# A change to a kernel

A Trainium2 kernel in Tile. Each change is traced through the code before it is run; then its result is given, and at the end why.

## The inputs

From the reference program:

~~~python
D_MODEL = 1024
BATCH = 1
SEQ = 512
DEPTH = 1
DEC_BATCH = 8
DEC_SEQ = 4
PAST_LEN = 4096
PAGE_SIZE = 128
D_RNN = D_MODEL
N_LRU_BLOCKS = 8
LRU_BLOCK = D_RNN // N_LRU_BLOCKS
CONV_LRU = 4
LRU_C = 8.0
N_HEADS = 8
N_KV = 2
HEAD_DIM = D_MODEL // N_HEADS
WINDOW = 128
N_BUCKETS = 32
MAX_EXACT = N_BUCKETS // 2
MAX_DISTANCE = 128
D_FF = 4 * D_MODEL
CONV_FF = 3
EPS = 1e-6
Q_COLS = N_HEADS * HEAD_DIM
KV_COLS = N_KV * HEAD_DIM
IN_COLS = D_RNN + Q_COLS + 2 * KV_COLS + 2 * D_MODEL
kernel_name = "hawk_swa_sink_convffn_step"
_drawn_inputs = setup_inputs
def setup_inputs(seed: int = 0) -> dict:
    key = jax.random.key(seed)
    ks = jax.random.split(key, 32)
    nrm = lambda k, shape, s: s * jax.random.normal(k, shape, jnp.float32)
    u = jax.random.uniform(ks[20], (DEPTH, D_RNN), jnp.float32, 0.9, 0.999)
    sa = u ** (1.0 / LRU_C)
    return {
        "x_prompt": nrm(ks[0], (BATCH, SEQ, D_MODEL), 1.0),
        "x_sample": nrm(ks[1], (DEC_BATCH, DEC_SEQ, D_MODEL), 1.0),
        "state_lru_h": nrm(ks[2], (DEPTH, DEC_BATCH, D_RNN), 0.5),
        "state_lru_conv": nrm(ks[3], (DEPTH, DEC_BATCH, CONV_LRU - 1, D_RNN), 1.0),
        "cache_win_k": nrm(ks[4], (DEPTH, DEC_BATCH, WINDOW, N_KV, HEAD_DIM), 1.0),
        "cache_win_v": nrm(ks[5], (DEPTH, DEC_BATCH, WINDOW, N_KV, HEAD_DIM), 1.0),
        "state_ffn_conv": nrm(ks[6], (DEPTH, DEC_BATCH, CONV_FF - 1, 2 * D_FF), 1.0),
        "norm_mix_pre": 1.0 + nrm(ks[7], (DEPTH, D_MODEL), 0.05),
        "norm_mix_post": 1.0 + nrm(ks[8], (DEPTH, D_MODEL), 0.05),
        "norm_ffn_pre": 1.0 + nrm(ks[9], (DEPTH, D_MODEL), 0.05),
        "norm_ffn_post": 1.0 + nrm(ks[10], (DEPTH, D_MODEL), 0.05),
        "w_in": nrm(ks[11], (DEPTH, D_MODEL, IN_COLS), D_MODEL ** -0.5),
        "conv_lru_w": nrm(ks[12], (DEPTH, CONV_LRU, D_RNN), CONV_LRU ** -0.5),
        "conv_lru_b": nrm(ks[13], (DEPTH, D_RNN), 0.01),
        "lru_wr": nrm(ks[14], (DEPTH, N_LRU_BLOCKS, LRU_BLOCK, LRU_BLOCK), LRU_BLOCK ** -0.5),
        "lru_br": nrm(ks[15], (DEPTH, D_RNN), 0.1),
        "lru_wi": nrm(ks[16], (DEPTH, N_LRU_BLOCKS, LRU_BLOCK, LRU_BLOCK), LRU_BLOCK ** -0.5),
        "lru_bi": nrm(ks[17], (DEPTH, D_RNN), 0.1),
        "lru_lambda": jnp.log(sa) - jnp.log1p(-sa),
        "w_lru_o": nrm(ks[18], (DEPTH, D_RNN, D_MODEL), D_RNN ** -0.5),
        "w_attn_o": nrm(ks[19], (DEPTH, Q_COLS, D_MODEL), Q_COLS ** -0.5),
        "w_out": nrm(ks[21], (DEPTH, D_MODEL, D_MODEL), D_MODEL ** -0.5),
        "attn_sink": nrm(ks[22], (DEPTH, N_HEADS), 1.0),
        "rel_bias": nrm(ks[23], (N_BUCKETS, N_HEADS), 0.5),
        "w_up": nrm(ks[24], (DEPTH, D_MODEL, 2 * D_FF), D_MODEL ** -0.5),
        "ffn_conv_w": nrm(ks[25], (DEPTH, CONV_FF, 2 * D_FF), CONV_FF ** -0.5),
        "ffn_conv_b": nrm(ks[26], (DEPTH, 2 * D_FF), 0.01),
        "w_down": nrm(ks[27], (DEPTH, D_FF, D_MODEL), D_FF ** -0.5),
    }
def setup_inputs(seed=0):
    import zlib
    import numpy as np
    out = dict(_drawn_inputs(seed))
    spreads = {}
    factors = {'ffn_conv_b': 6.958}
    for name, (base, spread) in spreads.items():
        noise = np.random.default_rng([zlib.crc32(name.encode()), seed]).standard_normal(out[name].shape)
        drawn = base * np.exp(spread * noise) if base else spread * noise
        out[name] = __import__('jax').numpy.asarray(drawn.astype(out[name].dtype))
    for name, factor in factors.items():
        out[name] = (out[name] * factor).astype(out[name].dtype)
    return out
~~~

## The kernel

This version passes the check below. Parts that the changes do not touch are left out, as marked.

~~~python
import math
from contextlib import ExitStack
import numpy as np
import concourse.bass as bass
import concourse.tile as tile
from concourse import mybir
from concourse.masks import make_identity
from concourse._compat import with_exitstack
F32 = mybir.dt.float32
F32R = mybir.dt.float32r
AF = mybir.ActivationFunctionType
ALU = mybir.AluOpType
AX = mybir.AxisListType
P = 128
D = 1024
KD = D // P
SEQ = 512
DB = 8
DT = 4
NS = DB * DT
NT = SEQ + NS
HALF = ((0, 256), (256, NT))
HALF2 = ((0, 272), (272, NT))
HN = 272
BP = SEQ - HN
NH = 8
NKV = 2
HD = 128
WIN = 128
NBK = 32
# ... lines 31 to 33 left out
NEG = -1.0e30
EPS = 1e-6
SCALE = HD ** -0.5
SKEY = 2 * WIN + NKV * NS
# ... lines 38 to 59 left out
FB = (1.0,)
LASTS = 4
HELD = 5
TY = 1
TX = 4
DNS = 5
LAST_PLACES = {29: ('p3', 'p1', 'a22'), 30: ('p3', 'p1', 'a22'), 31: ('p1', 'a22')}
FIRST = 5
# ... lines 68 to 74 stand in the diff
def _bucket(d):
    n = np.maximum(d, 0)
    nf = np.maximum(n, 1).astype(np.float32)
    large = 16 + (np.log(nf / np.float32(16)) / np.float32(math.log(8.0)) * np.float32(16)).astype(np.int32)
    return np.where(n < 16, n, np.minimum(large, NBK - 1))
def _shape_constants():
    t = np.arange(WIN)
    ohp = np.zeros((NBK, WIN), np.float32)
    ohp[_bucket(WIN - 1 - t), t] = 1.0
    ohs = np.zeros((DT, NBK, SKEY), np.float32)
    msk = np.full((2, DB // 2, NH, DT, SKEY), NEG, np.float32)
    for tq in range(DT):
        for kv in range(NKV):
            hs = slice(4 * kv, 4 * kv + 4)
            for j in range(WIN):
                dd = tq + WIN - j
                if 0 <= dd < WIN:
                    ohs[tq, _bucket(np.array(dd)), kv * WIN + j] = 1.0
                    msk[:, :, hs, tq, kv * WIN + j] = 0.0
            for b in range(DB):
                for tk in range(DT):
                    dd = tq - tk
                    if 0 <= dd < WIN:
                        col = 2 * WIN + kv * NS + b * DT + tk
                        ohs[tq, _bucket(np.array(dd)), col] = 1.0
                        msk[b // 4, b % 4, hs, tq, col] = 0.0
    hsel = np.zeros((NH, DB // 2, NH, DT), np.float32)
    for h in range(NH):
        hsel[h, :, h, :] = 1.0
    return {
        "c_ohp": ohp,
        "c_ohs": ohs.reshape(DT * NBK, SKEY),
        "c_msk": msk.reshape(2, P, SKEY),
        "c_hsel": hsel.reshape(NH, P),
    }
@with_exitstack
def hawk_step(ctx, tc, I, O):
    nc = tc.nc
    act, dve, pool, pe = nc.scalar, nc.vector, nc.gpsimd, nc.tensor
    keep = ctx.enter_context(tc.tile_pool(name="const", bufs=1))
    sp = ctx.enter_context(tc.tile_pool(name="slots", bufs=S_BUFS))
    wp = ctx.enter_context(tc.tile_pool(name="wsplit", bufs=W_BUFS))
    tp = ctx.enter_context(tc.tile_pool(name="temps", bufs=T_BUFS))
    rp = ctx.enter_context(tc.tile_pool(name="raw", bufs=RAW_BUFS))
    smp = ctx.enter_context(tc.tile_pool(name="small", bufs=4))
    psm = ctx.enter_context(tc.tile_pool(name="psm", bufs=3, space=bass.MemoryType.PSUM))
    psx = ctx.enter_context(tc.tile_pool(name="psx", bufs=5, space=bass.MemoryType.PSUM))
# ... lines 122 to 124 left out
    cp = mixer.enter_context(tc.tile_pool(name="mixer_const", bufs=1))
    mixer.enter_context(tc.manual_schedule(engines={act.engine, dve.engine, pool.engine}))
    def S(name, dt=F32):
        return sp.tile([P, SLOT], dt, tag="s", name=name)
    def T(name, dt=F32):
        return tp.tile([P, FLAT + 4], dt, tag="t", name=name)
    def RAW(name):
        return rp.tile([P, D], F32, tag="raw", name=name)
    def PM(name):
        return psm.tile([P, 512], F32, tag="mm", name=name)
    def PX(name):
        return psx.tile([P, 512], F32, tag="aux", name=name)
    def SM(name, shape, tag="sm"):
        return smp.tile(shape, F32, tag=tag, name=name)
    def f32(ap):
        return ap.bitcast(F32)
    def mm(out, l, r, start, stop):
        pe.matmul(out, l, r, start=start, stop=stop)
    def sub(out, a, b):
        dve.tensor_tensor(out=out, in0=a, in1=b, op=ALU.subtract)
    def mul(out, a, b):
        dve.tensor_tensor(out=out, in0=a, in1=b, op=ALU.mult)
    def add(out, a, b):
# ... lines 148 to 154 stand in the diff
    def sides():
        for e in sorted((e for e in side if e[0] <= now[0]), key=lambda e: e[:2]):
            try:
                e[0] = now[0] + (next(e[2]) or 1)
            except StopIteration:
                side.remove(e)
    def tick(target=0, dt=1):
        now[0] += dt
# ... lines 163 to 171 stand in the diff
            f()
        last.clear()
# ... lines 174 to 183 stand in the diff
    def wsrc(key):
        kind = key[0]
        if kind in ("wr", "wi"):
            return I["lru_" + kind][0, 4 * key[1]:4 * key[1] + 4].rearrange("n c d -> c n d")
        w = {"in": w_in, "lo": I["w_lru_o"][0], "ao": I["w_attn_o"][0], "out": I["w_out"][0]}[kind]
        c = key[-1]
        return w[:, c * P:(c + 1) * P].rearrange("(k p) n -> p k n", p=P)
    qkv_order = (16, 18, 8, 9, 10, 11, 17, 19, 12, 13, 14, 15)
    order = [("in", c) for c in qkv_order]
    order += [("in", c) for c in range(8)]
    order += [("in", 28 + c) for c in range(5)] + [("wg", 0)] + [("in", 28 + c) for c in range(5, 8)]
    order += [("ao", c) for c in range(8)] + [("wg", 1)]
    order += [("in", 20 + c) for c in range(8)]
    order += [("lo", c) for c in range(8)]
    order += [("out", c) for c in range(8)]
    wpos = {k: i for i, k in enumerate(order)}
    in_slots = {("out", c) for c in range(3, 8)} | {("in", c) for c in qkv_order[3:FIRST]}
    wraw, wunits, wnext = {}, {}, [0]
    def wname(i):
        return "_".join(str(z) for z in order[i])
    def wload(i):
        key = order[i]
        raw = wraw[i] = rp.tile([P, KD, P], F32, tag="raw", name="raw_" + wname(i))
        if key[0] == "wg":
            for z, nme in enumerate(("lru_wr", "lru_wi")):
                nc.sync.dma_start(out=raw[:, 4 * z:4 * z + 4, :],
                                  in_=I[nme][0, 4 * key[1]:4 * key[1] + 4].rearrange("n c d -> c n d"))
        else:
            nc.sync.dma_start(out=raw, in_=wsrc(key))
    def wclaim(target):
        target = min(target, 2 * len(order))
        for i in range(len(wraw), min(len(order), (target + 1) // 2 + 2)):
            if target:
                wload(i)
# ... lines 218 to 224 stand in the diff
            if order[i] in in_slots:
                t_ = S(f"w{x}{u}_{wname(i)}", F32R)[:, 0:512]
                t_ = t_.rearrange("p (k n) -> p k n", k=4)
            else:
# ... lines 229 to 235 stand in the diff
        (eng or dve).tensor_tensor(out=hl[1], in0=raw, in1=f32(hl[0]), op=ALU.subtract)
    def upto(key, a, look):
        return 2 * (wpos[key] + look) + a + 1
    class Full:
        def __init__(self, name, half=HALF):
            self.name, self.half, self.t = name, half, {}
        def alloc(self, k):
            new = S if k or self.name not in APART else (lambda nm, dt: cp.tile([P, SLOT], dt, name=nm))
            self.t[k] = (new(f"{self.name}H{k}", F32R), new(f"{self.name}L{k}", F32R))
            return self.t[k]
        def get(self, k, a, j):
            lo, hi = self.half[a]
            return self.t[k][j][:, lo:hi]
    class Pairs:
        half = HALF2
        def __init__(self, name):
            self.name, self.t = name, {}
        def get(self, k, a, j):
# ... lines 254 to 259 stand in the diff
            wh, wl = (wunits[2 * wpos[key] + k // 4][j][:, k % 4, :] for j in range(2))
            xh, xl = X.get(k, a, 0), X.get(k, a, 1)
            mm(ps[:, :n], wh, xh, k == 0, False)
            mm(ps[:, :n], wh, xl, False, False)
            mm(ps[:, :n], wl, xh, False, k == KD - 1)
    def step(key, X, a, done, target=None, look=2, quick=False):
        first_ = key == order[0] and a == 0
        ps = first_ps if first_ else PM("pm" + "_".join(str(z) for z in key) + f"_{a}")
        if first_:
            pass
        elif quick:
            mmhalf(ps, key, X, a, range(4))
            now[0] += 0.5
# ... lines 273 to 282 stand in the diff
    TOK = [(i * P, P, xp[i * P:(i + 1) * P, :]) for i in range(4)] + [(SEQ, NS, xs)]
    rows_a = cp.tile([32, P], F32, name="rows_a")
    act.dma_start(out=rows_a[0:8, :], in_=I["norm_mix_pre"].rearrange("o (k p) -> (o k) p", p=P))
    warm = keep.tile([P, 1], F32, name="warm")
    act.activation(warm, epst, AF.Sqrt)
    xt = {}
    def xload(i, halves=(0, 1)):
        t0, n, src = TOK[i]
        for z in halves:
            xt[i, z] = S(f"x{i}_{z}")
            nc.sync.dma_start(out=xt[i, z][:n, 0:512], in_=src[:, 512 * z:512 * z + 512])
    raw0 = wraw[0] = rp.tile([P, KD, P], F32, tag="raw", name="raw_" + wname(0))
    for z in range(2):
        xload(0, (z,))
# ... lines 297 to 310 stand in the diff
        nc.sync.dma_start(out=rows_a[r:r + 8, :], in_=I[nme].rearrange("o (k p) -> (o k) p", p=P))
    pv = keep.tile([P, 96], F32, name="pv")
# ... lines 313 to 319 stand in the diff
    for z in range(KEEP):
        dummy(z)
    G_PRE, G_POST, G_FPRE, G_FPOST, C_W, C_B, C_BR, C_BI, C_LAM = 0, 8, 16, 24, 32, 64, 72, 80, 88
    def newton_rstd(r, v, s_, sq):
        act.activation(s_, sq, AF.Sqrt, scale=1.0 / D, bias=epst)
        dve.tensor_scalar(v, sq, 1.0 / D, EPS, ALU.mult, ALU.add)
        dve.reciprocal(r, s_)
        mul(s_, r, r)
        stt(s_, s_, -0.5, v, ALU.mult, ALU.mult)
        stt(r, s_, 1.5, r, ALU.add, ALU.mult)
    h = Full("h")
    for k in range(KD):
        h.alloc(k)
    ss = cp.tile([P, 4, 5], F32, name="ss")
    dve.memset(ss, 1.0)
    def xsquare(i, z, on_act):
        n = TOK[i][1]
        j_, x_, o_ = T(f"jk{i}_{z}")[:n, 0:512], xt[i, z][:n, 0:512], ss[:n, z, i:i + 1]
        if on_act:
            act.activation(j_, x_, AF.Square, accum_out=o_)
        else:
            dve.scalar_tensor_tensor(out=j_, in0=x_, scalar=1.0, in1=x_, op0=ALU.mult, op1=ALU.mult, accum_out=o_)
    def xsquares(i):
        xsquare(i, 0, True)
        xsquare(i, 1, False)
# ... lines 345 to 351 left out
    def hsplit(k, a, ps):
        g = pv[:, G_PRE + k:G_PRE + k + 1]
        act.activation(h.get(k, a, 0), ps, AF.Copy, scale=g)
        stt(h.get(k, a, 1), ps, g, f32(h.get(k, a, 0)), ALU.mult, ALU.subtract)
    xsquare(0, 0, True)
    xsquare(1, 0, False)
    act.copy(pv[:, 0:8], ps0[:, 0:8])
    u0, u1 = wclaim(2)
    first_ps = PM("pm_first")
    def first_mm(k, i0, i1, start=False, stop=False):
        mm(first_ps[:, :256], wunits[k // 4][i0][:, k % 4, :], h.get(k, 0, i1), start, stop)
    ps_ta = []
    def turn_a(z):
        for kk in (2 * z, 2 * z + 1):
# ... lines 366 to 388 stand in the diff
    def keep_a(k):
        act.copy(xn[k][:, 0:256], ps_ta[k // 2][:, k % 2 * 256:k % 2 * 256 + 256])
    def keep_b(k, ps):
        (dve.tensor_copy if k % 4 > 1 else act.copy)(xn[k][:, 256:NT], ps[:, :288])
    def put_away():
# ... lines 394 to 400 stand in the diff
            ps = PX(f"ps_tb{k}")
            for i in (2, 3, 4):
                t0, n, _ = TOK[i]
                pe.transpose(ps[:, t0 - 256:t0 - 256 + n], xtile(i, k), ident[:n, :n])
            tb.append(ps)
            last.append(lambda k=k, ps=ps: hsplit(k, 1, ps[:, :288]))
        last.extend(lambda k=k, ps=tb[k]: keep_b(k, ps) for k in ks)
    def roots(i0, i1):
        dg = T(f"dg_{i0}")
        t0 = TOK[i0][0]
        spans = [(TOK[i][0] - t0, TOK[i][1], i) for i in range(i0, i1)]
        n = spans[-1][0] + spans[-1][1]
        last.append(lambda: xrstd(i0, i1))
        for o, w, i in spans:
# ... lines 415 to 425 stand in the diff
        last.extend(lambda k=k: keep_a(k) for k in range(6))
        yield
        turn_b(range(4))
        last.extend(lambda k=k: keep_a(k) for k in (6, 7))
        yield
        turn_b(range(4, KD))
        last.extend(lambda i=i: xsquares(i) for i in (3, 4))
        yield
        yield from roots(2, 5)
        dve.tensor_scalar(rq, ss[:, 1, 0:4], SCALE, None, ALU.mult)
    rows_b = cp.tile([64, P], F32, name="rows_b")
    nc.sync.dma_start(out=rows_b[0:32, :], in_=I["conv_lru_w"].rearrange("o t (k p) -> (o t k) p", p=P))
    for r, nme in ((32, "conv_lru_b"), (40, "lru_br"), (48, "lru_bi"), (56, "lru_lambda")):
        nc.sync.dma_start(out=rows_b[r:r + 8, :], in_=I[nme].rearrange("o (k p) -> (o k) p", p=P))
    fv = keep.tile([P, 256], F32, name="fv")
    rows_f = cp.tile([P, 2, P], F32, name="rows_f")
    fw = I["ffn_conv_w"].rearrange("o t (k p) -> (o t k) p", p=P)
    nc.sync.dma_start(out=rows_f[:, 0, :], in_=fw[0:128, :])
    nc.sync.dma_start(out=rows_f[0:64, 1, :], in_=fw[128:192, :])
    nc.sync.dma_start(out=rows_f[64:128, 1, :], in_=I["ffn_conv_b"].rearrange("o (k p) -> (o k) p", p=P))
    cc = cp.tile([P, 8], F32, name="cc")
    cneg = cp.tile([P, 8], F32, name="cneg")
    la = cp.tile([P, 8], F32, name="la")
    lz = cp.tile([P, 8], F32, name="lz")
    lz2 = cp.tile([P, 8], F32, name="lz2")
    st_rows = [S(f"st_rows{z}") for z in range(2)]
    for z, t_ in enumerate(st_rows):
        zs = slice(512 * z, 512 * z + 512)
        nc.sync.dma_start(out=t_[0:24, 0:512], in_=I["state_lru_conv"][0, :, :, zs].rearrange("b i d -> (b i) d"))
        nc.sync.dma_start(out=t_[24:32, 0:512], in_=I["state_lru_h"][0, :, zs])
    stT = cp.tile([P, KD, 32], F32, name="stT")
    def params():
        ps = PX("ps_rows")
        pe.transpose(ps[:, 0:32], rows_a[:, :], ident[:32, :32])
        pe.transpose(ps[:, 32:96], rows_b[:, :], ident[:64, :64])
        pe.transpose(ps[:, 128:256], rows_f[:, 0, :], ident)
        pe.transpose(ps[:, 256:384], rows_f[:, 1, :], ident)
        px = PX("ps_st")
        for k in range(KD):
            pe.transpose(px[:, k * 32:(k + 1) * 32], st_rows[k // 4][:32, (k % 4) * P:(k % 4 + 1) * P], ident[:32, :32])
# ... lines 466 to 468 left out
        dve.tensor_copy(stT, px[:, 0:256].rearrange("p (k r) -> p k r", k=KD))
# ... lines 470 to 472 left out
        act.activation(la, la, AF.Exp, scale=-1.0)
# ... lines 474 to 476 left out
        pmul = lambda o, x, y: pool.tensor_tensor(out=o, in0=x, in1=y, op=ALU.mult)
        pmul(lz, lz, la)
        pmul(lz2, lz, lz)
        pool.tensor_scalar(cc, lz2, 1.0 / 17.0, 1.0 / 15.0, ALU.mult, ALU.add)
# ... lines 481 to 484 left out
        pool.tensor_scalar(la, lam, -1.0, 0.0, ALU.mult, ALU.max)
        pool.tensor_scalar(cc, cc, 2.0, None, ALU.mult)
        pool.tensor_tensor(out=cc, in0=cc, in1=la, op=ALU.add)
        pool.tensor_scalar(cneg, cc, -8.0, None, ALU.mult)
        pool.tensor_scalar(cc, cc, 8.0, None, ALU.mult)
        yield
    sinkb = cp.tile([P, NH], F32, name="sinkb")
    nc.sync.dma_start(out=sinkb, in_=I["attn_sink"].partition_broadcast(P))
    sink8 = cp.tile([NH, 1], F32, name="sink8")
    nc.sync.dma_start(out=sink8, in_=I["attn_sink"].rearrange("o h -> h o"))
    hsel = cp.tile([NH, P], F32, name="hsel")
    nc.sync.dma_start(out=hsel, in_=I["c_hsel"])
    sinkr = cp.tile([P, 1], F32, name="sinkr")
    lt = cp.tile([P, DB // 2, NH, DT], F32, name="lt")
    pool.memset(lt, 0.0)
    rel4 = cp.tile([P, NH], F32, name="rel4")
    for t in range(DT):
        nc.sync.dma_start(out=rel4[32 * t:32 * t + 32, :], in_=I["rel_bias"])
    biasS = cp.tile([P, 2, SKEY], F32, name="biasS")
# ... lines 504 to 517 stand in the diff
            for b in range(DB // 2):
                pool.tensor_copy(lt[32 * t:32 * t + 32, b, :, t], rel4[32 * t:32 * t + 32, :])
        ohs = T("ohs")[:, 0:SKEY]
        nc.sync.dma_start(out=ohs, in_=I["c_ohs"])
        mk = []
        for g in range(2):
            m_ = T(f"mk{g}")[:, 0:SKEY]
            nc.sync.dma_start(out=m_, in_=I["c_msk"][g])
            mk.append(m_)
        yield 2
        ps = PX("ps_bs")
        mm(ps[:, 0:SKEY], lt.rearrange("p b h t -> p (b h t)"), ohs, True, True)
        mm(ps[:, 384:385], hsel, sink8, True, True)
# ... lines 531 to 535 left out
    def load_rep(hp):
        r = rscr[2 * hp:2 * hp + 2, :]
        pool.dma_start(out=rrep[hp], in_=bass.AP(r.tensor, r.offset, [[3 * WIN, 2], [0, P], [1, 3 * WIN]]))
    def load_btab(hp):
        bt = S(f"btab{hp}")[:, 0:512].rearrange("p (h j) -> p h j", h=2)
        src = rrep[hp][:, :, :]
        a = bass.AP(src.tensor, src.offset + WIN - 1, [[3 * WIN - 1, P], [3 * WIN * P, 2], [1, 2 * WIN]])
        pool.dma_start(out=bt, in_=a)
        btab[hp] = bt
    def cache_shift():
        for src, dst in (("cache_win_k", "s_win_k"), ("cache_win_v", "s_win_v")):
            act.dma_start(out=O[dst][0, :, 0:WIN - DT, :, :].rearrange("b j k d -> b (j k d)"),
                           in_=I[src][0, :, DT:WIN, :, :].rearrange("b j k d -> b (j k d)"))
        yield
    qs = cp.tile([P, DB, NH, DT], F32, name="qs")
    kn = cp.tile([P, NKV, NS], F32, name="kn")
    vn = cp.tile([P, NKV, NS], F32, name="vn")
    Q, K, V, A = Full("q"), Full("k"), Full("v"), Full("a")
    def split_ps(X, k, a, ps, extra=()):
        n = HALF[a][1] - HALF[a][0]
        act.activation(X.get(k, a, 0), ps[:, :n], AF.Copy)
        for dst, src in extra:
            act.copy(dst, src)
        sub(X.get(k, a, 1), ps[:, :n], f32(X.get(k, a, 0)))
    def scaled(dst, ps, a):
        lo, hi = HALF[a]
        mul(dst, ps[:, :hi - lo], rep[:, lo:hi])
# ... lines 563 to 568 left out
    def k_out(kv, kt):
        px = PX(f"pk{kv}")
        pe.transpose(px[:, 0:P], kt, ident)
# ... lines 572 to 576 left out
    def k_done(kv, a, ps):
        t = T(f"ks{kv}_{a}")
        scaled(t[:, 0:HALF[a][1] - HALF[a][0]], ps, a)
        if a == 0:
            K.alloc(kv)
            last.append(lambda: split_ps(K, kv, a, t))
        else:
            kt = SM(f"klast{kv}", [P, P])
            last.append(lambda: split_ps(K, kv, a, t, [(kn[:, kv, :], t[:, 256:288]), (kt, t[:, 128:256])]))
            start_at(now[0] + 2, k_out(kv, kt))
    vtmp = {}
    def v_tok(kv, v):
        px = PX(f"pv{kv}")
        for n in range(4):
            pe.transpose(px[:, n * P:(n + 1) * P], v[:, n * P:(n + 1) * P], ident)
        yield
        vh, vl = V.alloc(kv)
        act.activation(vh[:, 0:512], px, AF.Copy)
# ... lines 595 to 599 left out
    def v_done(kv, a, ps):
        lo, hi = HALF[a]
        if a == 0:
            vtmp[kv] = T(f"v{kv}")
        v = vtmp[kv]
        scaled(v[:, lo:hi], ps, a)
        if a == 1:
            act.copy(vn[:, kv, :], v[:, SEQ:NT])
            start_at(now[0] + 1, v_tok(kv, v))
    def softmax_a(s3, nh, sink, nm):
        st = SM("st_" + nm, [P, 6, 2], "st")
        mx, ng, sm, dn, ex = (st[:, z, :nh] for z in range(5))
        dve.tensor_reduce(mx, s3, AX.X, ALU.max)
        dve.tensor_tensor(out=mx, in0=mx, in1=sink, op=ALU.max)
        dve.tensor_scalar(ng, mx, -1.0, None, ALU.mult)
        sub(dn, sink, mx)
        for j in range(nh):
            act.activation(s3[:, j, :], s3[:, j, :], AF.Exp, bias=ng[:, j:j + 1], accum_out=sm[:, j:j + 1])
        act.activation(ex, dn, AF.Exp)
        return sm, ex
    def softmax_b(s3, nh, sm, ex):
# ... lines 621 to 627 stand in the diff
            mul(qs[:, :, hd, :], qs[:, :, hd, :], r)
        yield
    pvps = {}
    def attn_unit(hp, n):
        kv, np_ = hp // 2, n // 2
        nk = 1 if n == 0 else 2
        w = nk * P
        k0 = (n + 1) * P - w
        kh, kl = (K.t[kv][j][:, k0:k0 + w] for j in range(2))
        ps = PX(f"psc{hp}_{n}")
        for j in range(2):
            qh, ql = (Q.t[2 * hp + j][z][:, n * P:(n + 1) * P] for z in range(2))
            o = ps[:, j * w:(j + 1) * w]
            mm(o, qh, kh, True, False)
            mm(o, ql, kh, False, False)
            mm(o, qh, kl, False, True)
        yield
        s = T(f"s{hp}_{n}")
        s3 = s[:, 0:2 * w].rearrange("p (h j) -> p h j", h=2)
        stt(s3, ps[:, 0:2 * w].rearrange("p (h j) -> p h j", h=2), rq[:, n:n + 1], btab[hp][:, :, 2 * WIN - w:2 * WIN],
            ALU.mult, ALU.add)
        se = softmax_a(s3, 2, sinkb[:, 2 * hp:2 * hp + 2], f"{hp}_{n}")
        yield
        softmax_b(s3, 2, *se)
        yield
        pt = PX(f"pt{hp}_{n}")
        for ch in range(nk):
            for j in range(2):
                pe.transpose(pt[:, (2 * ch + j) * P:(2 * ch + j + 1) * P], s3[:, j, ch * P:(ch + 1) * P], ident)
        yield
        tH, tL = T(f"tH{hp}_{n}", F32R), T(f"tL{hp}_{n}", F32R)
        act.activation(tH[:, 0:2 * w], pt[:, 0:2 * w], AF.Copy)
        sub(tL[:, 0:2 * w], pt[:, 0:2 * w], f32(tH[:, 0:2 * w]))
        yield
        if n % 2 == 0:
            pvps[hp] = PX(f"pvp{hp}_{np_}")
        pvp = pvps[hp]
        o = pvp[:, (n % 2) * 256:(n % 2 + 1) * 256]
        for ch in range(nk):
            vh, vl = (V.t[kv][z][:, k0 + ch * P:k0 + (ch + 1) * P] for z in range(2))
            th, tl = (x[:, ch * 256:(ch + 1) * 256] for x in (tH, tL))
            mm(o, vh, th, ch == 0, False)
            mm(o, vl, th, False, False)
            mm(o, vh, tl, False, ch == nk - 1)
        if n % 2 == 1:
            yield
            for j in range(2):
                hd = 2 * hp + j
# ... lines 676 to 678 left out
                oh, ol = (A.get(hd, 0, z) if np_ == 0 else A.t[hd][z][:, 256:512] for z in range(2))
                oh, ol = (x.rearrange("p (n q) -> p n q", n=2) for x in (oh, ol))
                act.activation(oh, src, AF.Copy)
                sub(ol, src, f32(oh))
    vnt = cp.tile([NKV * NS, HD], F32, name="vnt")
    pso = [None]
    def sample_rows():
        px = PX("pkn")
        pe.transpose(px[:64, 0:P], kn.rearrange("p k n -> p (k n)"), ident)
        pe.transpose(px[:64, P:2 * P], vn.rearrange("p k n -> p (k n)"), ident)
# ... lines 689 to 692 left out
        for t_, dst in ((knt, "s_win_k"), (vnt, "s_win_v")):
# ... lines 694 to 696 left out
    def sample_attn(g):
# ... lines 698 to 705 left out
        for half in range(2):
# ... lines 707 to 713 left out
        for half in range(2):
            kt = S(f"kcT{g}{half}")
            act.activation(kt[:, 0:512], pxs[half], AF.Copy)
            kcT.append(kt)
        yield
        ps = PX(f"pss{g}")
        qg = qs[:, 4 * g:4 * g + 4, :, :].rearrange("p b h t -> p (b h t)")
        mm(ps[:, 2 * WIN:SKEY], qg, kn.rearrange("p k n -> p (k n)"), True, True)
        for b in range(4):
            mm(ps[32 * b:32 * b + 32, 0:2 * WIN], qs[:, 4 * g + b, :, :].rearrange("p h t -> p (h t)"),
               kcT[b // 2][:, (b % 2) * 256:(b % 2) * 256 + 256], True, True)
        yield
        s = T(f"ss{g}")
        stt(s[:, 0:SKEY], ps[:, 0:SKEY], SCALE, biasS[:, g, :], ALU.mult, ALU.add)
        s3 = s[:, 0:SKEY].rearrange("p (o j) -> p o j", o=1)
        se = softmax_a(s3, 1, sinkr, f"smp{g}")
        yield
        softmax_b(s3, 1, *se)
        yield
        px = PX(f"pst{g}")
        pe.transpose(px[:, 0:P], s[:, 0:P], ident)
        pe.transpose(px[:, P:2 * P], s[:, P:2 * P], ident)
        pe.transpose(px[:64, 2 * P:3 * P], s[:, 2 * P:SKEY], ident)
        yield
        pt = T(f"spt{g}")
        dve.tensor_copy(pt[:, 0:2 * P], px[:, 0:2 * P])
        dve.tensor_copy(pt[:64, 2 * P:3 * P], px[:64, 2 * P:3 * P])
        po = PX(f"pso{g}")
        mm(po[:, 0:HD], pt[:64, 2 * P:3 * P], vnt, True, False)
        for kv in range(NKV):
            for b in range(4):
                mm(po[32 * b:32 * b + 32, 0:HD], pt[:, kv * P + 32 * b:kv * P + 32 * b + 32],
                   vraw[:, b, kv * HD:(kv + 1) * HD], False, kv == NKV - 1)
        yield
        so = T(f"so{g}")[:, 0:HD]
        dve.tensor_copy(so, po[:, 0:HD])
        yield
        px = PX(f"psot{g}")
        pe.transpose(px[:, 0:P], so, ident)
        yield
        ov = px[:, 0:P].rearrange("p (b h t) -> p b h t", b=4, h=NH)
        for hd in range(NH):
            oh, ol = (A.t[hd][z][:, SEQ + 16 * g:SEQ + 16 * g + 16].rearrange("p (b t) -> p b t", b=4)
                      for z in range(2))
            act.activation(oh, ov[:, :, hd, :], AF.Copy)
            sub(ol, ov[:, :, hd, :], f32(oh))
    stage = cp.tile([P, KD, 36], F32, name="stage")
    L = Full("l", HALF2)
    xrt, xc, rg, lt_t = {}, {}, {}, {}
    def xr_done(c, a, ps):
        if a == 0:
            xr = xrt[c] = T(f"xr{c}")
            pool.memset(xr[:, 0:3], 0.0)
            pool.tensor_copy(xr[:, SEQ + 3:SEQ + 3 + 7 * DB].rearrange("p (b i) -> p b i", b=DB)[:, :, 0:3],
                             stT[:, c, 0:24].rearrange("p (b i) -> p b i", b=DB))
            scaled(xr[:, 3:259], ps, 0)
            return
        xr = xrt[c]
        smpv = xr[:, SEQ + 3:SEQ + 3 + 7 * DB].rearrange("p (b i) -> p b i", b=DB)
        mul(xr[:, 259:515], ps[:, 0:256], rep[:, 256:512])
        mul(smpv[:, :, 3:7], ps[:, 256:288].rearrange("p (b t) -> p b t", b=DB),
            rep[:, SEQ:NT].rearrange("p (b t) -> p b t", b=DB))
# ... lines 776 to 782 stand in the diff
        for t in range(1, 4):
            wv = pv[:, C_W + 8 * t + c:C_W + 8 * t + c + 1]
            stt(xc[c][:, 0:FLAT], xr[:, t:t + FLAT], wv, xc[c][:, 0:FLAT], ALU.mult, ALU.add)
        pool.tensor_copy(stage[:, c, 0:3], xr[:, SEQ:SEQ + 3])
        pool.tensor_copy(stage[:, c, 3:27].rearrange("p (b i) -> p b i", b=DB), smpv[:, :, 4:7])
    def gates(c):
        xH, xL = T(f"xcH{c}", F32R), T(f"xcL{c}", F32R)
        act.activation(xH[:, 0:FLAT], xc[c][:, 0:FLAT], AF.Copy)
        sub(xL[:, 0:FLAT], xc[c][:, 0:FLAT], f32(xH[:, 0:FLAT]))
        rg[c] = cp.tile([P, SLOT], F32, name=f"rg{c}") if c < RG_APART else S(f"rg{c}")
        yield
        pss = []
        for z in range(2):
            wh, wl = (wunits[2 * wpos["wg", c // 4] + z][j][:, c % 4, :] for j in range(2))
            for a in range(2):
                f0 = slice(a * (FLAT // 2), (a + 1) * (FLAT // 2))
                ps = PX(f"pg{z}{a}_{c}")
                o = ps[:, :FLAT // 2]
                mm(o, wh, xH[:, f0], True, False)
                mm(o, wh, xL[:, f0], False, False)
                mm(o, wl, xH[:, f0], False, True)
                pss.append(ps)
        yield
        ig = T(f"ig{c}")
        for z, bcol, dst in ((0, C_BR, rg[c]), (1, C_BI, ig)):
# ... lines 808 to 813 stand in the diff
        t1 = lt_t[c] = T(f"lt{c}")[:, 0:FLAT]
        act.activation(r_t := T(f"th{c}")[:, 0:FLAT], r, AF.Tanh, scale=cc[:, c:c + 1])
        act.activation(r, r, AF.Exp, scale=cneg[:, c:c + 1])
        a2 = t1
        pool.tensor_tensor(out=a2, in0=r, in1=r, op=ALU.mult)
        yield
        stt(t1, a2, 1.0, r_t, ALU.add, ALU.mult)
        dve.tensor_scalar(t1, t1, 0.0, None, ALU.max)
        pool.memset(t1[:, 0:1], 1.0)
    def lru_scan(c):
        r, t1, ix = rg[c], lt_t[c], xc[c]
        act.activation(t1, t1, AF.Sqrt)
        pool.tensor_tensor(out=ix[:, 0:FLAT], in0=ix[:, 0:FLAT], in1=t1, op=ALU.mult)
# ... lines 827 to 830 left out
        hs = T(f"hs{c}")
        dve.tensor_tensor_scan(hs[:, 0:FLAT], r[:, 0:FLAT], ix[:, 0:FLAT], 0.0, ALU.mult, ALU.add)
# ... lines 833 to 835 left out
        oh, ol = (x[:, SEQ:NT].rearrange("p (b t) -> p b t", b=DB) for x in (lh, ll))
        act.activation(lh[:, 0:SEQ], hs[:, 0:SEQ], AF.Copy)
        act.activation(oh, hv[:, :, 0:4], AF.Copy)
# ... lines 839 to 842 left out
    def lru_states():
        o_t = rp.tile([36, D], F32, tag="raw", name="lru_rows")
        for hf in range(2):
            px = PX(f"plr{hf}")
            for j in range(4):
                pe.transpose(px[:36, j * P:(j + 1) * P], stage[:, 4 * hf + j, :], ident)
            yield
            dve.tensor_copy(o_t[:, hf * 512:(hf + 1) * 512], px[:36, :])
        pool.dma_start(out=O["p_lru_conv"][0, 0], in_=o_t[0:3, :])
        pool.dma_start(out=O["s_lru_conv"][0].rearrange("b i d -> (b i) d"), in_=o_t[3:27, :])
        pool.dma_start(out=O["p_lru_h"][0], in_=o_t[27:28, :])
        pool.dma_start(out=O["s_lru_h"][0], in_=o_t[28:36, :])
        yield
    def once(f, *args):
        f(*args)
# ... lines 858 to 869 stand in the diff
    start_at(19, sample_rows())
    start_at(SAMPLE[0] - 4, scale_qs())
    for g in range(2):
        start_at(SAMPLE[g] - 3, sample_attn(g))
    for c in range(8):
        start_at(GATES[c], gates(c))
        start_at(EXPS[c], lru_exp(c))
        start_at(SCANS[c], lru_scan(c))
    handlers = {16: (k_done, 0), 17: (k_done, 1), 18: (v_done, 0), 19: (v_done, 1)}
    for hd in range(NH):
# ... lines 880 to 883 left out
    for z, c in enumerate(qkv_order[:FIRST]):
        step(("in", c), h, 0, in_done(c), target=2 * z + 4 if z + 2 <= FIRST else 2 * FIRST)
    for z, c in enumerate(qkv_order[:FIRST]):
        step(("in", c), h, 1, in_done(c), target=2 * FIRST + (0, 2, 4, 6, 6)[z])
    for c in qkv_order[FIRST:]:
# ... lines 889 to 891 left out
        for a in range(2):
            step(("in", c), h, a, lambda a, ps, c=c: xr_done(c, a, ps))
    sg, gl = {}, {}
    def gate_done(dst, c, name, raw):
        def f(a, ps):
            lo, hi = HALF[a]
            if a == 0:
# ... lines 899 to 905 stand in the diff
    for c in range(8):
        raw = 42 + 2 * c < GATES[0] + 1
        for a in range(2):
            step(("in", 28 + c), h, a, gate_done(sg, c, "ga", raw), look=1 if now[0] + 1 >= GATES[0] else 2)
        if raw:
            start_at(GATES[0] + c + 1, once(gate_later, sg, c))
    def ao_done(c):
        def f(a, ps):
            lo, hi = HALF[a]
            mul(sg[c][:, lo:hi], sg[c][:, lo:hi], ps[:, :hi - lo])
        return f
    for c in range(8):
        for a in range(2):
            step(("ao", c), A, a, ao_done(c), look=1 if now[0] + 1 <= GATES[3] + 2 else 2)
    for c in range(8):
        raw = 75 + 2 * c > GATES[7] + 1 and c < 7
        for a in range(2):
            step(("in", 20 + c), h, a, gate_done(gl, c, "gl", raw), look=1 if now[0] + 1 <= GATES[7] + 2 else 2)
        if raw:
            start_at(SCANS[7] + c - 1, once(gate_later, gl, c))
    start_at(now[0] + 8, lru_states())
    x1 = [S(f"x1_{k}") for k in range(KD)]
    def x_again():
        for k in range(KD):
            nc.sync.dma_start(out=x1[k][:, 0:NT], in_=xdram[k])
        yield
    start_at(now[0] + 3, x_again())
    M = Pairs("m")
    def lo_done(c):
        def f(a, ps):
            lo, hi = HALF2[a]
            g = gl[c][:, lo:hi]
            mul(g, g, ps[:, :hi - lo])
            pool.tensor_tensor(out=g, in0=g, in1=sg[c][:, lo:hi], op=ALU.add)
            def split_m():
                act.activation(M.get(c, a, 0), g, AF.Copy)
                sub(M.get(c, a, 1), g, f32(M.get(c, a, 0)))
            late.append(split_m)
# ... lines 944 to 948 left out
    def stats(acc, nch, nm, more=None):
        ps = PX("pst_" + nm)
        for z in range(nch):
            mm(ps[:, z:z + 1], acc[:, z * P:(z + 1) * P], ones[:, 0:1], z == 0, more is None and z == nch - 1)
        for z in range(nch if more is not None else 0):
            mm(ps[:, z:z + 1], more[:, z * P:(z + 1) * P], ones[:, 0:1], False, z == nch - 1)
# ... lines 955 to 958 left out
    def diag(r, n, nm):
        dg = T("dg_" + nm)
        for z in range((n + P - 1) // P):
            w = min(P, n - z * P)
            dve.tensor_scalar(dg[:, z * P:z * P + w], ident[:, :w], r[:, z:z + 1], None, ALU.mult)
        return dg
    def spread(dg, n, nm):
        rep = PX("rep_" + nm)
        mm(rep[:, :n], ones, dg[:, :n], True, True)
# ... lines 968 to 1004 left out
    def norm_chain(a, acc):
# ... lines 1006 to 1008 left out
        with tc.high_priority(offset=HP):
            r = stats(acc, nch, f"m{a}")
            yield YS[a]
            dg = diag(r, n, f"m{a}")
        yield YA[a]
        with tc.high_priority(offset=HP):
            rep = spread(dg, n, f"m{a}")
# ... lines 1016 to 1043 left out
        with tc.high_priority(offset=HP):
            r = stats(acc2, nch, f"f{a}")
            yield YS[a]
            dg = diag(r, n, f"f{a}")
        yield YB[a]
        with tc.high_priority(offset=HP):
            rep = spread(dg, n, f"f{a}")
# ... lines 1051 to 1108 left out
        def f(a, ps):
            lo, hi = HALF2[a]
            n = hi - lo
            act.activation(mt[c][:, lo:hi], ps[:, :n], AF.Copy)
            sq_sum(acc, mt[c][:, lo:hi], n, c == 0, f"wo{a}_{c}")
        return f
    QL = 32 // CH - 1
# ... lines 1116 to 1135 left out
    held = [x for x in halves_ if x[1] == QL - 1 and x[2] >= HELD and x[3] == 0]
# ... lines 1137 to 1144 left out
        if key[0] in "eq":
# ... lines 1146 to 1156 left out
        if key in raws:
# ... lines 1158 to 1172 left out
            raws[key] = raw = rp.tile([P, KD, P], F32, tag="raw", name=nm)
# ... lines 1174 to 1180 left out
        if key[0] in "eq":
# ... lines 1182 to 1202 left out
    def do_high(key):
        src, hl = source(key), []
# ... lines 1205 to 1213 left out
    def do_low(key):
        hl, src = usplit[key]
# ... lines 1216 to 1232 left out
    at, more = [0], [0]
# ... lines 1234 to 1257 left out
    def product(ps, ws, nm, start, stop):
        for k in range(4):
            wh, wl = (ws[j][:, k, :] for j in range(2))
# ... lines 1261 to 1306 left out
    turn, todo = [0], {}
# ... lines 1308 to 1311 left out
    def slot(k=1, lag=1, limit=10 ** 6):
# ... lines 1313 to 1351 left out
        ps, e = pst.setdefault(p_, {}), e_.setdefault(p_, {})
# ... lines 1353 to 1394 left out
    def down(q, c, a, done):
        lo, hi = HALF[a]
        ps = PM(f"pmdn_{q}_{c}_{a}")
        for k in range(CH):
            wh, wl = (usplit["dl", k, c // 4][j][:, c % 4, :] if q == QL else usplit["dn", q, c][j][:, k, :]
# ... lines 1400 to 1406 left out
        def f(a, ps):
            lo, hi = HALF[a]
            if q == 0:
                if a == 0:
                    ft[c] = S(f"ft{c}")
                act.activation(ft[c][:, lo:hi], ps[:, :hi - lo], AF.Copy)
            else:
                add(ft[c][:, lo:hi], ft[c][:, lo:hi], ps[:, :hi - lo])
# ... lines 1415 to 1455 left out
    at[0], s_ = nearly - AHEAD, 0
# ... lines 1457 to 1478 left out
    def finish_b(acc):
        lo, hi = HALF[1]
        n = hi - lo
        dg = diag(stats(acc, 3, "o1", sq7), n, "o1")
        yield FB[0]
        rep = spread(dg, n, "o1")
# ... lines 1485 to 1490 left out
    def rows_t(i):
        t0, nn, _ = TOK[i]
        dst = yp[t0:t0 + nn, :] if i < 4 else ys
# ... lines 1494 to 1503 left out
        def f(a, ps):
            lo, hi = HALF[a]
            n = hi - lo
            f_ = ft[c][:, lo:hi]
            add(f_, f_, ps[:, :n])
            if c < 7:
                sq_sum(acc, f_, n, c == 0, f"ft{a}_{c}")
            else:
                sq_sum(sq7, f_, n, True, "")
# ... lines 1513 to 1522 left out
    def tokens(i, kk):
        ps = PM(f"ptok{i}_{kk}")
        t = slice(i * P, (i + 1) * P)
        for k in range(CH):
            wh, wl = (usplit["dl", k, kk][j].rearrange("p k n -> p (k n)") for j in range(2))
# ... lines 1528 to 1549 left out
    def ends(z):
        ps = PM(f"pend{z}")
        o = ps[:, 0:256]
        for k in range(CH):
            wh, wl = (usplit["dl", k, 1][j].rearrange("p k n -> p (k n)")[:, 256 * z:256 * z + 256]
# ... lines 1555 to 1587 left out
        ps = tokens(i, kk)
# ... lines 1589 to 1632 left out
def kernel(**inputs):
# ... lines 1634 to 1636 left out
    arrays, I, O = {}, {}, {}
    for name in _INS:
        a = np.ascontiguousarray(inputs[name])
        arrays[f"in_{name}_dram"] = a
        I[name] = nc.dram_tensor(f"in_{name}_dram", a.shape, mybir.dt.from_np(a.dtype), kind="ExternalInput").ap()
    for name, a in _shape_constants().items():
        arrays[f"in_{name}_dram"] = a
        I[name] = nc.dram_tensor(f"in_{name}_dram", a.shape, mybir.dt.from_np(a.dtype), kind="ExternalInput").ap()
    for i, (name, shape) in enumerate(_OUTS):
        O[name] = nc.dram_tensor(f"out_{i}_dram", shape, F32, kind="ExternalOutput").ap()
# ... lines 1647 to 1650 left out
~~~

## The check

Each version is built for the chip and then run in the instruction-level simulator with its race detector on. The run must end, and the outputs must be finite and agree with the reference within bounds. A version can fail by a data race, a semaphore race, a deadlock, NaN or inf, wrong values, a read of memory that it has not written, or a refusal by the build. The simulator fills memory that was never written with NaN and refuses most reads of bytes that still belong to an earlier tile. Tile gives a tile its slot at its first write; tiles of one tag take their slots in the order in which the code first writes them, while other ready work may be reordered; a deadlock over slots is found when the kernel is built.

## Change 1, to the kernel above

~~~diff
--- before.py
+++ after.py
@@ -68,7 +68,8 @@
 ATTN = (8, 10, 12, 14, 16, 18, 20, 22, 24, 27, 30, 33, 36, 39, 42, 45)
 SAMPLE = (41, 46)
 WARM = 5
-KEEP = 2
+KEEP = 3
+FILL = 2
 GATES = (51, 53, 55, 57, 73, 74, 75, 76)
 EXPS = (58, 59, 60, 61, 78, 79, 80, 81)
 SCANS = (62, 63, 65, 67, 82, 83, 85, 86)
@@ -148,7 +149,7 @@
         dve.tensor_tensor(out=out, in0=a, in1=b, op=ALU.add)
     def stt(out, a, s_, b, op0, op1):
         dve.scalar_tensor_tensor(out=out, in0=a, scalar=s_, in1=b, op0=op0, op1=op1)
-    side, now, serial, late, last = [], [0], [0], [], []
+    side, now, serial, late, last, mids, after = [], [0], [0], [], [], [], []
     def start_at(t, gen):
         serial[0] += 1
         side.append([t, serial[0], gen])
@@ -163,9 +164,12 @@
         todo = late[:]
         late.clear()
         split = [wsplit_hi(u) for u in wclaim(target)]
-        sides()
         for f in todo:
             f()
+        sides()
+        for f in after:
+            f()
+        after.clear()
         for u in split:
             wsplit_lo(*u)
         for f in last:
@@ -174,10 +178,10 @@
     def flush():
         while side or late:
             tick()
+    ones = keep.tile([P, P], F32, name="ones")
+    pool.memset(ones, 1.0)
     ident = keep.tile([P, P], F32, name="ident")
     make_identity(nc, ident)
-    ones = keep.tile([P, P], F32, name="ones")
-    pool.memset(ones, 1.0)
     epst = keep.tile([P, 1], F32, name="epst")
     pool.memset(epst, EPS)
     w_in, w_up, w_dn = I["w_in"][0], I["w_up"][0], I["w_down"][0]
@@ -218,7 +222,7 @@
         got = list(range(wnext[0], target))
         wnext[0] = max(wnext[0], target)
         return got
-    def wsplit_hi(un):
+    def wsplit_hi(un, eng=None):
         i, u = un // 2, un % 2
         hl = []
         for x in "hl":
@@ -229,7 +233,10 @@
                 t_ = wp.tile([P, 4, P], F32R, tag="w", name=f"w{x}{u}_{wname(i)}")
             hl.append(t_)
         raw = wraw[i][:, 4 * u:4 * u + 4, :]
-        act.activation(hl[0], raw, AF.Copy)
+        if eng is None:
+            act.activation(hl[0], raw, AF.Copy)
+        else:
+            eng.tensor_copy(hl[0], raw)
         wunits[un] = hl
         return raw, hl
     def wsplit_lo(raw, hl, eng=None):
@@ -254,6 +261,17 @@
             if (k // 2, a) not in self.t:
                 self.t[k // 2, a] = [S(f"{self.name}{x}{k // 2}_{a}", F32R) for x in "HL"]
             return self.t[k // 2, a][j][:, (k % 2) * HN:(k % 2 + 1) * HN]
+    def mmhalf_low_last(ps, key, X, a):
+        wh, wl = ([wunits[2 * wpos[key] + k // 4][j][:, k % 4, :] for k in range(KD)] for j in range(2))
+        n = X.half[a][1] - X.half[a][0]
+        for k in range(KD):
+            mm(ps[:, :n], wh[k], X.get(k, a, 0), k == 0, False)
+            mm(ps[:, :n], wh[k], X.get(k, a, 1), False, False)
+        for f in mids:
+            f()
+        mids.clear()
+        for k in range(KD):
+            mm(ps[:, :n], wl[k], X.get(k, a, 0), False, k == KD - 1)
     def mmhalf(ps, key, X, a, ks=range(KD)):
         n = X.half[a][1] - X.half[a][0]
         for k in ks:
@@ -273,10 +291,14 @@
             sides()
             mmhalf(ps, key, X, a, range(4, 8))
             done(a, ps)
+        elif len(wunits) <= 2 * FIRST and a == 0 and key in order[1:3]:
+            mmhalf_low_last(ps, key, X, a)
         else:
             mmhalf(ps, key, X, a)
         tick(upto(key, a, look) if target is None else target, 0.5 if quick else 1)
-        if not quick:
+        if first_:
+            after.append(lambda: mids.insert(1, lambda: done(a, ps)))
+        elif not quick:
             (last if len(wunits) <= 2 * FIRST and a == 0 else late).append(lambda: done(a, ps))
     xp = I["x_prompt"][0]
     xs = I["x_sample"].rearrange("b t d -> (b t) d")
@@ -297,14 +319,14 @@
         xload(1, (z,))
         nc.sync.dma_start(out=raw0[:, 4 * z:4 * z + 4, :], in_=wsrc(order[0])[:, 4 * z:4 * z + 4, :])
     wload(1)
+    relx = cp.tile([NBK, NH], F32, name="relx")
+    nc.sync.dma_start(out=relx, in_=I["rel_bias"])
+    ohp = T("ohp")[:NBK, 0:WIN]
+    nc.sync.dma_start(out=ohp, in_=I["c_ohp"])
     xload(2)
     wload(2)
     xload(3)
     xload(4)
-    relx = cp.tile([NBK, NH], F32, name="relx")
-    nc.sync.dma_start(out=relx, in_=I["rel_bias"])
-    ohp = T("ohp")[:NBK, 0:WIN]
-    nc.sync.dma_start(out=ohp, in_=I["c_ohp"])
     wload(3)
     wload(4)
     for r, nme in ((8, "norm_mix_post"), (16, "norm_ffn_pre"), (24, "norm_ffn_post")):
@@ -313,7 +335,7 @@
     pw = PM("ps_warm")
     ps0 = PX("ps_rows_a0")
     def dummy(z):
-        mm(pw[:, (z % 4) * P:(z % 4 + 1) * P], ones, ident, True, True)
+        mm(pw[:, (z % 4) * P:(z % 4 + 1) * P], ones, ones, True, True)
     for z in range(WARM):
         dummy(z)
     pe.transpose(ps0[:, 0:8], rows_a[0:8, :], ident[0:8, 0:8])
@@ -366,23 +388,29 @@
             ps_ta.append(PX(f"ps_ta{kk}"))
             for q in range(4):
                 pe.transpose(ps_ta[-1][:, q * P:(q + 1) * P], xtile(q % 2, 2 * kk + q // 2), ident)
+    def first_low(z):
+        for k in range(4 * z, 4 * z + 4):
+            first_mm(k, 1, 0, stop=k == KD - 1)
     turn_a(0)
+    for z in range(FILL):
+        dummy(z)
     ks = (0, 2, 1, 3, 4, 6, 5, 7)
     for q, k in enumerate(ks):
-        if q == 4:
-            xsquare(1, 1, False)
-            wsplit_lo(*wsplit_hi(u1), eng=pool)
+        if q in (0, 4):
+            raw, hl = wsplit_hi((u0, u1)[q // 4], eng=dve)
         hsplit(k, 0, ps_ta[k // 2][:, k % 2 * 256:k % 2 * 256 + 256])
-        if q == 0:
-            wsplit_lo(*wsplit_hi(u0), eng=pool)
+        if q in (0, 4):
+            wsplit_lo(raw, hl, eng=pool)
         first_mm(k, 0, 0, start=q == 0)
-        if q:
+        if q not in (0, 4):
             first_mm(ks[q - 1], 0, 1)
-        if q == 2:
+        if q == 3:
+            first_mm(k, 0, 1)
+            first_low(0)
             turn_a(1)
     first_mm(ks[-1], 0, 1)
-    for k in range(KD):
-        first_mm(k, 1, 0, stop=k == KD - 1)
+    first_low(1)
+    xsquare(1, 1, False)
     xn = [S(f"xn{k}") for k in range(KD)]
     xdram = drp.tile([KD, P, NT], F32, name="xdram")
     tb = []
@@ -394,7 +422,7 @@
         for k in range(KD):
             pool.dma_start(out=xdram[k], in_=xn[k][:, 0:NT])
             yield
-    rep = S("rep")
+    rep = cp.tile([P, NT], F32, name="rep")
     rq = cp.tile([P, 4], F32, name="rq")
     def turn_b(ks):
         for k in ks:
@@ -415,11 +443,16 @@
             last.append(lambda o=o, w=w, i=i: dve.tensor_scalar(dg[:, o:o + w], ident[:, :w], ss[:, 1, i:i + 1], None,
                                                                 ALU.mult))
         yield
-        ps = PX(f"ps_rep{i0}")
-        mm(ps[:, 0:n], ones, dg[:, 0:n], True, True)
-        act.copy(rep[:, t0:t0 + n], ps[:, 0:n])
+        def spread_roots():
+            ps = PX(f"ps_rep{i0}")
+            mm(ps[:, 0:n], ones, dg[:, 0:n], True, True)
+            act.copy(rep[:, t0:t0 + n], ps[:, 0:n])
+        if i0:
+            spread_roots()
+        else:
+            mids.insert(0, spread_roots)
     def norms():
-        last.append(lambda: xsquare(0, 1, True))
+        xsquare(0, 1, True)
         yield from roots(0, 2)
         last.append(lambda: xsquares(2))
         yield
@@ -504,14 +537,14 @@
     rscr = drp.tile([NH, 3 * WIN], F32, name="rscr")
     rrep = [drp.tile([2, P, 3 * WIN], F32, name=f"rrep{hp}") for hp in range(4)]
     btab = {}
+    rvec = T("rvec")[:NH, 0:3 * WIN]
     def attn_tables():
+        pool.memset(rvec, NEG)
+        yield
         ps = PX("ps_ohp")
         mm(ps[:NH, 0:WIN], relx, ohp, True, True)
-        rvec = T("rvec")[:NH, 0:3 * WIN]
-        pool.memset(rvec, NEG)
-        yield
-        dve.tensor_copy(rvec[:, WIN:2 * WIN], ps[:NH, 0:WIN])
-        pool.dma_start(out=rscr, in_=rvec)
+        mids.append(lambda: dve.tensor_copy(rvec[:, WIN:2 * WIN], ps[:NH, 0:WIN]))
+        mids.append(lambda: pool.dma_start(out=rscr, in_=rvec))
         yield
     def sample_tables():
         for t in range(DT):
@@ -621,7 +654,7 @@
         add(sm, sm, ex)
         dve.reciprocal(sm, sm)
         for j in range(nh):
-            dve.tensor_scalar(s3[:, j, :], s3[:, j, :], sm[:, j:j + 1], None, ALU.mult)
+            after.append(lambda j=j: act.activation(s3[:, j, :], s3[:, j, :], AF.Copy, scale=sm[:, j:j + 1]))
     def scale_qs():
         r = rep[:, SEQ:NT].rearrange("p (b t) -> p b t", b=DB)
         for hd in range(NH):
@@ -776,7 +809,7 @@
         xc[c] = S(f"xc{c}")
         act.activation(xc[c][:, 0:FLAT], xr[:, 0:FLAT], AF.Identity, bias=pv[:, C_B + c:C_B + c + 1],
                        scale=pv[:, C_W + c:C_W + c + 1])
-        late.append(lambda: xr_taps(c))
+        after.append(lambda: xr_taps(c))
     def xr_taps(c):
         xr = xrt[c]
         smpv = xr[:, SEQ + 3:SEQ + 3 + 7 * DB].rearrange("p (b i) -> p b i", b=DB)
@@ -808,6 +841,7 @@
             for a in range(2):
                 f0 = slice(a * (FLAT // 2), (a + 1) * (FLAT // 2))
                 act.activation(dst[:, f0], pss[2 * z + a][:, :FLAT // 2], AF.Sigmoid, bias=pv[:, bcol + c:bcol + c + 1])
+        yield
         mul(xc[c][:, 0:FLAT], ig[:, 0:FLAT], xc[c][:, 0:FLAT])
     def lru_exp(c):
         r = rg[c][:, 0:FLAT]
@@ -858,12 +892,12 @@
         yield
     start_at(1, norms())
     start_at(13, put_away())
-    start_at(3, attn_tables())
+    start_at(1, attn_tables())
     start_at(9, params())
     start_at(14, cache_shift())
     for hp in range(4):
-        start_at((4, 6, 13, 20)[hp], once(load_rep, hp))
-        start_at((5, 10, 17, 26)[hp], once(load_btab, hp))
+        start_at((3, 5, 11, 18)[hp], once(load_rep, hp))
+        start_at((4, 8, 15, 24)[hp], once(load_btab, hp))
     start_at(12, sample_tables())
     for u, (hp, n) in enumerate((hp, n) for hp in range(4) for n in range(4)):
         start_at(ATTN[u], attn_unit(hp, n))
@@ -899,7 +933,7 @@
                 dst[c] = S(f"{name}{c}")
             scaled(dst[c][:, lo:hi], ps, a)
             if a == 1 and not raw:
-                gate_later(dst, c)
+                start_at(now[0] + 1, once(gate_later, dst, c))
         return f
     def gate_later(dst, c):
         act.activation(dst[c][:, 0:NT], dst[c][:, 0:NT], AF.Sigmoid)
~~~

### Trace

1. Hunks in order.
 - `KEEP` goes from 2 to 3 and `FILL = 2` is new: more `dummy` matmuls into `pw`.
 - Lists `mids` and `after` are new. `tick` now runs `todo`, then `sides()`, then `after`, then the low splits, then `last`.
 - `ones` is filled before `ident`, and `dummy` multiplies `ones` by `ones`.
 - `wsplit_hi` takes an engine.
 - `mmhalf_low_last` is new. It runs the `mids` between the high and low weight products.
 - `step` uses it for `order[1:3]` at a == 0. The first step's `done` goes through `after` into `mids` at index 1.
 - The loads of `relx` and `ohp` move earlier.
 - The opening loop over `ks` reorders `hsplit`, `first_mm` and `first_low`; `xsquare(1, 1, False)` moves behind it.
 - `rep` moves from tag "s" to `cp`. `spread_roots` goes into `mids` for i0 == 0.
 - `attn_tables` starts at 1, and its copy and DMA go into `mids`. `rvec` is made earlier.
 - Softmax scaling moves to ACT through `after`; `xr_taps` goes to `after`. `gates` gains a yield. The start times of `load_rep` and `load_btab` move, and `gate_later` becomes a `start_at`.

2. The opening loop: are all 24 products of `first_ps` issued once? High by high: q = 0..7. High weight by low x: q = 1, 2, 3 issue ks[0], ks[1], ks[2], and q == 3 adds k = 3. q = 4 issues none, q = 5, 6, 7 issue ks[4], ks[5], ks[6], and the line after the loop issues ks[7]. Low weight by high x: `first_low(0)` covers k = 0..3 at q == 3, where the ks so far are {0, 2, 1, 3}; `first_low(1)` covers the rest. That is 8 of each. Unit 0 is split at q = 0 and unit 1 at q = 4, before the k ≥ 4 products. Start is only at q == 0 and stop only at k = 7 of the last loop. The sums are complete.

3. `dummy` with `ones` twice: `pool.memset(ones, 1.0)` comes before it, and `pw` is only a warm-up bank here. The DVE `tensor_copy` into an F32R tile writes SBUF from SBUF, and the `subtract` on the Pool engine reads SBUF only, so no operand is in PSUM.

4. `mids`, trip by trip. Step 1 is ("in", 16), a = 0, target 4. Its tick sets now to 1. `norms` (lower serial) does `xsquare(0, 1, True)`, queues xrstd and the `dg` scalings in `last`, and yields to 2. `attn_tables` fills `rvec` and yields to 2. After the tick, `after` receives the insertion of `done`.

5. Step 2 is ("in", 18). len(wunits) is 4 and the key is in `order[1:3]`, so `mmhalf_low_last` runs with `mids` empty. Its tick sets now to 2. `norms` resumes: `mids.insert(0, spread_roots)`, queues `xsquares(2)`, yields. `attn_tables` resumes: `mm(ps[:NH, 0:WIN], relx, ohp, True, True)` is issued into PX "ps_ohp", and the copy and the DMA are appended. Then `after` does `mids.insert(1, ...)`. So mids = [spread_roots, done of 16, copy of ps_ohp into rvec, DMA to rscr].

6. Step 3 is ("in", 8), with 6 units: the four mids run in that order. Is `rep` written before its first read? `act.copy(rep[:, t0:t0 + n], ps[:, 0:n])` comes before `done`, which by `handlers` is `k_done(0, 0)` and reads `rep[:, 0:256]` in `scaled`. In code order that holds. `load_rep(0)` at 3 runs in this step's tick, behind the DMA to `rscr`, so the DRAM order holds as well.

7. Now the slots of tag "aux": `psx` has bufs=5. First writes in code order: ps_rows_a0 (1), ps_ta0 and ps_ta1 by `turn_a(0)` (2, 3), ps_ta2 and ps_ta3 by `turn_a(1)` (4, 5), then ps_ohp (6) and ps_rep0 (7). ps_ohp gets the slot of ps_rows_a0, free after `act.copy(pv[:, 0:8], ps0[:, 0:8])`. Which slot can ps_rep0 get?

8. First candidate: a ps_ta bank. Each is read by `keep_a`: `act.copy(xn[k][:, 0:256], ps_ta[k // 2]...)`. These are queued by `norms` in its third resume, at now = 3, and run from `last` at the end of step 3's tick. They lie on ACT behind spread_roots' `act.copy` into `rep`, which reads ps_rep0. `tc.manual_schedule(engines={act.engine, dve.engine, pool.engine})` covers ACT, so the code's order stands there; none of the four frees before ps_rep0 has been read.

9. Second candidate: ps_ohp's own bank. Its only reader is `dve.tensor_copy(rvec[:, WIN:2 * WIN], ps[:NH, 0:WIN])`, mids entry 3. Entry 2 on the same engine is `mul(dst, ps[:, :hi - lo], rep[:, lo:hi])`, which waits for `rep`. `rep` waits for the ACT copy, which waits for the matmul into ps_rep0, which waits for a slot. DVE also keeps the code's order. The ring closes: slot → DVE copy → DVE mul → rep → ps_rep0 → slot.

10. Did the old version have the same ring? There ps_rep0 was written at tick 2 as the sixth tile, taking ps_rows_a0's slot, and was freed by its own ACT copy. ps_ohp came seventh at tick 3 and took that slot. The change exchanged the two and put the reader of ps_ohp behind a reader of `rep`. Does anything unseen free a bank? The body of `xrstd` is left out; a further PX there would only take one more slot. `in_done` is left out too, but the handlers table maps 16 to `k_done`.

11. Remaining places. Softmax through `after`: the scalings run in the same tick, behind `sides()`, and the transposes come a yield later. `gates`' added yield delays only the `mul` into `xc`; for c = 0 it falls at 54, before `lru_scan` at 62, and for c = 7 at 79, before 86. `rep` in `cp` adds 544 × 4 = 2176 bytes per partition; the total cannot be formed from what is printed.

12. Weighing: steps 7 to 9 give a cycle over the five aux banks that holds on every schedule keeping ACT and DVE in code order. It appears when slots are assigned, before any value is computed. The forecast is a deadlock found at the build; the remaining doubt is how strictly the manual schedule holds DVE to the code's order.

Verdict before the run: it deadlocks (chance of passing: 7 in 100).

### Result

The version deadlocked.

~~~text
DeadlockException: Deadlock detected!
Tile ps_rep0_384 (needed by I-385, InstMatmult from kernel.py::143) is waiting for a slot of tag 'aux' of pool 'psx' (bufs=5); all of that tag's slots are held by ps_ohp_359, ps_ta0_175, ps_ta1_180, ps_ta2_211, ps_ta3_216.
Tile raw_in_12_670 (needed by I-671, InstDMACopy from kernel.py::216) is waiting for a slot of tag 'raw' of pool 'raw' (bufs=5); all of that tag's slots are held by raw_in_10_134, raw_in_11_401, raw_in_17_447, raw_in_19_624, raw_in_9_132.
If the tiles on a line above must be live at the same time, raise bufs= for their tag or give some of them another tag.
  line 1681, in kernel: with tile.TileContext(nc) as tc:
~~~

## Trying a fix

Steps 7 to 9 found it. The first line of the message has `ps_rep0` waiting for tag "aux" (`bufs=5`), held by `ps_ohp` and `ps_ta0` to `ps_ta3`. The line on tag "raw" likely follows, as later splits stand behind the stalled ACT copy. A repair must put the reader of `ps_ohp` ahead of `spread_roots`.

~~~diff
--- before.py
+++ after.py
@@ -298,5 +298,5 @@
         tick(upto(key, a, look) if target is None else target, 0.5 if quick else 1)
         if first_:
-            after.append(lambda: mids.insert(1, lambda: done(a, ps)))
+            after.append(lambda: mids.insert(2, lambda: done(a, ps)))
         elif not quick:
             (last if len(wunits) <= 2 * FIRST and a == 0 else late).append(lambda: done(a, ps))
@@ -544,5 +544,5 @@
         ps = PX("ps_ohp")
         mm(ps[:NH, 0:WIN], relx, ohp, True, True)
-        mids.append(lambda: dve.tensor_copy(rvec[:, WIN:2 * WIN], ps[:NH, 0:WIN]))
+        mids.insert(0, lambda: dve.tensor_copy(rvec[:, WIN:2 * WIN], ps[:NH, 0:WIN]))
         mids.append(lambda: pool.dma_start(out=rscr, in_=rvec))
         yield
~~~

`mids` becomes the copy out of `ps_ohp`, `spread_roots`, the first `done`, then the DMA. The copy needs only the `ps_ohp` matmul and the `memset` of `rvec`, so the bank frees before `ps_rep0` asks for it, and `rep` is still written before `k_done` reads it. No tile is added. The doubt left is a later fault that this stop hid: tag "t", whose count is not printed, holds `rvec` earlier and `ig` one tick longer. Chance of passing: 80 in 100.

The patched version read memory that it had not written, or went out of bounds.

~~~text
RuntimeError: Attempt to read data for sbuf tensor rep_256 (id: 61) accessed memory that's uninitialized
~~~

### A second try, on top of the first

The ring over the "aux" banks is gone: the build passed, and a read that the deadlock hid now shows. The message names `rep`. Its columns 0:256 are written in the `mids` of step call 3, ahead of their readers. Columns 256:544 come from `roots(2, 5)`. `norms` starts at 1 and yields once a tick: it enters `roots(2, 5)` at tick 6 and spreads at tick 7. Step call 6 is ("in", 16) with a = 1; its `done` goes to `late` and runs in tick 7 as `k_done(0, 1)`, which reads `rep[:, 256:544]`. The change moved `sides()` behind `for f in todo`, so the read now precedes the write. The spread must come one tick sooner. Dropping the yield before `roots(2, 5)` does this and keeps the new order of `tick`; at the other printed readers no such collision shows.

~~~diff
--- before.py
+++ after.py
@@ -464,5 +464,4 @@
         turn_b(range(4, KD))
         last.extend(lambda i=i: xsquares(i) for i in (3, 4))
-        yield
         yield from roots(2, 5)
         dve.tensor_scalar(rq, ss[:, 1, 0:4], SCALE, None, ALU.mult)
~~~

At tick 5 `last` then holds the squares of blocks 3 and 4, `xrstd(2, 5)` and the `dg` scalings, in that order, so each reads finished values. The spread falls in tick 6, before the `todo` of tick 7. By then `keep_b` has freed the `ps_tb` banks, so `ps_rep2` finds a slot, and no tile is added. What remains is a collision of `todo` with `sides()` in left-out code, or a further fault that this read hid. Chance of passing: 83 in 100.

The patched version passed the check.

The run confirms that both faults are gone; the patched version was not run on a chip. The patch cures both by order. It gives up the tick between the last squares and `roots(2, 5)`, and the place of the `rvec` copy behind `done`. Two phrases are too strong. "must put the reader of `ps_ohp` ahead of `spread_roots`": ahead of `done` breaks the ring too. "must come one tick sooner": running `sides()` before `todo` in early ticks mends it. That `done` is `k_done`, and what `xrstd` does, rest on left-out lines.

## Why change 1 failed

A tile takes its slot at its first write, as stated under the check, and an engine under `tc.manual_schedule` keeps the code's order, which the first message bears out. So a bank is not free while its last reader stands behind an instruction that needs the waiting tile. Before the change `roots` wrote and copied its bank at once in the second tick, and the tile of the `relx` product came a tick later.

The second fault follows another rule. Tile derives its waits from the order in which the code names the accesses, so a read placed before the first write does not wait for that write, and here it finds bytes never written. Before the change `sides()` ran ahead of `todo`, and within the seventh tick the spread of the last columns preceded the `done` that reads them. Tile therefore adds no wait that would mend the new order; with Tile's own waits, the write has to come first in the code.

On a chip. The build stops while the instructions are being ordered, so no program exists and nothing reaches a chip.

The trace in hindsight. Steps 7 to 9 decided the first fault.

Step 8 is false in part: "These are queued by `norms` in its third resume, at now = 3". That holds for `keep_a` of k = 0 to 5 only; k = 6 and 7, the readers of `ps_ta3`, are queued a yield later, at now = 4. Both fall behind the `rep` copy, so the ring stands.

Step 10 is wrong to say that the change "put the reader of ps_ohp behind a reader of `rep`": before the change, `done` of the first step already ran from `last` in the second tick, and the copy into `rvec` came two ticks later. What the change added to close the ring is the exchange of the two first writes. The message lists no aux tile from the unseen `xrstd` or `in_done` among the holders. It also settles, for this case, step 12's doubt whether the manual schedule keeps DVE to code order.

The trace missed the second fault. Step 1 records that `tick` now runs `todo` before `sides()`, and step 6 checks `rep` for the first 256 columns only. Step 11 weighs the space of `rep` but not its later columns. The patched version passed once their write also came before its reader.

To carry over. When the first writes of two tiles of one tag change places, recount the slots in the new first-write order, and check that the release of some holder does not depend on the waiting tile, either through data or through an engine kept in code order. When two queues of postponed work change places, check for every range of a shared tile that its write still comes before its first read.
